# A change to a kernel

A Trainium2 kernel in raw Bass. Each change is traced through the code before it is run; then its result is given, and at the end why.

## The inputs

From the reference program:

~~~python
D_MODEL = 1024
BATCH = 1
SEQ = 1024
DEPTH = 2
GRID_W = 64
CTX_LEN = 256
HEAD_DIM = 64
N_FREQ = HEAD_DIM // 4
RET_HEADS = 4
SWA_Q_HEADS = 8
SWA_KV_HEADS = 2
GDN_HEADS = 4
RET_W = RET_HEADS * HEAD_DIM
SWA_W = SWA_Q_HEADS * HEAD_DIM
SWA_KV_W = SWA_KV_HEADS * HEAD_DIM
GDN_W = GDN_HEADS * HEAD_DIM
MIX_W = RET_W + SWA_W + GDN_W
IN_W = 4 * RET_W + SWA_W + 2 * SWA_KV_W + 4 * GDN_W + 4 * GDN_HEADS
WINDOW = 128
Q_BLOCK = 128
RET_CHUNK = 64
GDN_CHUNK = 64
CONV_W = 3
D_FF = ((8 * D_MODEL + 3 * 256 - 1) // (3 * 256)) * 256
ROPE_BASE = 10000.0
EPS = 1e-6
NEG_INF = -1e30
N_MOD = 6
kernel_name = 'hybrid_parallel_heads_dit_block'
_drawn_inputs = setup_inputs
def setup_inputs(seed: int = 0) -> dict:
    key = jax.random.key(seed)
    ks = jax.random.split(key, 20)
    def nrm(k, shape, scale):
        return jax.random.normal(k, shape, jnp.float32) * scale
    dt = jnp.exp(jax.random.uniform(ks[15], (DEPTH, 2, GDN_HEADS), jnp.float32,
                                    minval=np.log(1e-3), maxval=np.log(1e-1)))
    return {
        'x': nrm(ks[0], (BATCH, SEQ, D_MODEL), 1.0),
        'c': nrm(ks[1], (BATCH, D_MODEL), 1.0),
        'ctx': nrm(ks[2], (BATCH, CTX_LEN, D_MODEL), 1.0),
        'c_ctx': nrm(ks[3], (D_MODEL,), 1.0),
        'ada_w': nrm(ks[4], (DEPTH, D_MODEL, N_MOD * D_MODEL), 0.5 * D_MODEL ** -0.5),
        'ada_b': nrm(ks[5], (DEPTH, N_MOD * D_MODEL), 0.02),
        'norm_mix_w': 1.0 + nrm(ks[6], (DEPTH, D_MODEL), 0.02),
        'norm_ffn_w': 1.0 + nrm(ks[7], (DEPTH, D_MODEL), 0.02),
        'w_in': nrm(ks[8], (DEPTH, D_MODEL, IN_W), D_MODEL ** -0.5),
        'ret_rate': 5.0 + jnp.arange(RET_HEADS, dtype=jnp.float32) + nrm(ks[9], (DEPTH, 2, RET_HEADS), 0.1),
        'ret_norm_w': 1.0 + nrm(ks[10], (DEPTH, RET_W), 0.02),
        'swa_sinks': nrm(ks[11], (DEPTH, SWA_Q_HEADS), 1.0),
        'gdn_conv_w': nrm(ks[12], (DEPTH, CONV_W, 3 * GDN_W), CONV_W ** -0.5),
        'gdn_a_log': jnp.log(jax.random.uniform(ks[13], (DEPTH, 2, GDN_HEADS), jnp.float32,
                                                minval=1.0, maxval=16.0)),
        'gdn_dt_bias': dt + jnp.log(-jnp.expm1(-dt)),
        'gdn_norm_w': 1.0 + nrm(ks[14], (DEPTH, HEAD_DIM), 0.02),
        'w_out': nrm(ks[16], (DEPTH, MIX_W, D_MODEL), MIX_W ** -0.5),
        'w_ffn_in': nrm(ks[17], (DEPTH, D_MODEL, 2 * D_FF), D_MODEL ** -0.5),
        'w_ffn_out': nrm(ks[18], (DEPTH, D_FF, D_MODEL), D_FF ** -0.5),
        'final_norm_w': 1.0 + nrm(ks[19], (D_MODEL,), 0.02),
    }
def setup_inputs(seed=0):
    import zlib
    import numpy as np
    out = dict(_drawn_inputs(seed))
    spreads = {}
    factors = {'norm_mix_w': 7.427,
     'norm_ffn_w': 6.519,
     'ret_norm_w': 8.0,
     'swa_sinks': 8.0,
     'gdn_norm_w': 8.0,
     'final_norm_w': 2.833}
    for name, (base, spread) in spreads.items():
        noise = np.random.default_rng([zlib.crc32(name.encode()), seed]).standard_normal(out[name].shape)
        drawn = base * np.exp(spread * noise) if base else spread * noise
        out[name] = __import__('jax').numpy.asarray(drawn.astype(out[name].dtype))
    for name, factor in factors.items():
        out[name] = (out[name] * factor).astype(out[name].dtype)
    return out
~~~

## The kernel

This version passes the check below. Parts that the changes do not touch are left out, as marked.

~~~python
from contextlib import ExitStack
import numpy as np
import concourse.bass as bass
from concourse import mybir
ALU = mybir.AluOpType
ACT = mybir.ActivationFunctionType
AX = mybir.AxisListType
F32 = mybir.dt.float32
F32R = mybir.dt.float32r
P = 128
DM = 1024
KC = DM // P
# ... lines 13 to 158 left out
def modulation(nc, parts, cs, ada_w, ada_b, norms, ident, mods, x, x_in, x_landed, total):
    slices = token_slices(0)
    with Stage(nc, "ada") as st:
        squares = Squares(st, x, total, [st.sb(f"sq{i}", [P, 512])[:] for i in range(2)], slices)
        m = Modulation(nc, st, lambda name, shape: st.sb(name, [P] + shape)[:], parts, cs, ada_w, ada_b, norms, ident, mods)
        with nc.Block() as block:
# ... lines 165 to 174 left out
            def _(dve):
                m.vector_clear(dve)
                for k in range(KC):
                    for i in range(len(slices)):
                        squares.gather(dve, k, i)
                dve.wait_ge(squares.gathered, (KC - 1) * len(slices))
# ... lines 181 to 266 left out
class Squares:
    def __init__(self, st, x, total, scratch, slices, name="", order=range(KC)):
        self.x, self.total, self.scratch, self.slices, self.order = x, total, scratch, slices, order
        self.squared, self.gathered = st.sem(f"{name}squared"), st.sem(f"{name}gathered")
    def square(self, act, m, s):
# ... lines 272 to 274 left out
        if j >= 2:
            act.wait_ge(self.gathered, j - 1)
        to = self.total[:, t0:t0 + n] if m == 0 else self.scratch[j % 2][:, 0:n]
        act.activation(to, self.x[:, self.order[m], t0:t0 + n], ACT.Square).then_inc(self.squared, 1)
    def gather(self, dve, m, s):
        t0, n = self.slices[s]
        i = m * len(self.slices) + s
        j = i - len(self.slices)
        if m:
            dve.wait_ge(self.squared, i + 1)
            dve.tensor_tensor(self.total[:, t0:t0 + n], self.total[:, t0:t0 + n], self.scratch[j % 2][:, 0:n], ALU.add).then_inc(self.gathered, 1)
# ... lines 286 to 316 left out
        pr, before, after = [[carve("x", [768]) for _ in range(2)] for _ in range(3)]
# ... lines 318 to 786 left out
class TurnedNorm:
# ... lines 788 to 802 left out
    def pe_sums(self, pe, g, gathered, value):
        pe.wait_ge(gathered, value)
# ... lines 805 to 856 left out
def mixed_ffn(nc, layer, lo, x, x_copy, w_out, units, mod, affn, ones, eps, ident, total, ys, yr):
# ... lines 858 to 868 left out
    with Stage(nc, f"ffn{layer}") as st:
# ... lines 870 to 881 left out
        sq_mix = [Squares(st, x, total, spare, [slices[s] for s in early_s], "early_"), Squares(st, x, total, spare, [slices[s] for s in late_s], "late_", second)]
# ... lines 883 to 896 left out
        group = [early_s, late_s]
        gathers = [(KC - 1) * len(g) for g in group]
# ... lines 899 to 902 left out
        def pe_mix(pe, i, m, g):
# ... lines 904 to 911 left out
            for s in group[g]:
                t0, ln = slices[s]
                if q >= 2:
                    pe.wait_ge(free[u][s], q // 2)
                for k in range(KC):
                    f = slice(k * P, (k + 1) * P)
                    mm = three_passes(pe, bank[u][s][:, 0:ln], hi[:, f], lo_w[:, f], mixed_in(0, k)[:, t0:t0 + ln], mixed_in(1, k)[:, t0:t0 + ln],
                                      k == 0, k == KC - 1, {KC: w.used[1], KC + 1: w.used[0]}.get(i) if s == group[g][0] and k == 0 else None)
                    if s == group[g][0] and k == 0:
                        mm.then_inc(m_begun, 1)
                    if g == 1 and k == 4 and q == 0:
                        norm.pe_sums(pe, 0, sq_mix[0].gathered, gathers[0])
                    if g == 1 and k == 4 and q == 1:
                        norm.pe_spread(pe, 0, free[1], MB)
                mm.then_inc(full[u][s], 1)
        def dve_add(dve, i, m, g):
            q = i % KC
            u = q % 2
            dve.wait_ge(x_in[m], 16)
            for s in group[g]:
                t0, ln = slices[s]
                v = 1 if t0 < CTX else 0
                dve.wait_ge(full[u][s], q // 2 + 1)
                dve.scalar_tensor_tensor(x[:, m, t0:t0 + ln], bank[u][s][:, 0:ln], mod[:, 2 * KC + m, v:v + 1], x[:, m, t0:t0 + ln],
                                         ALU.mult, ALU.add).then_inc(free[u][s], 1)
        def act_split(act, n):
            if n < 7:
                act.wait_ge(m_landed[n % 2], n // 2 * 16 + 16)
                act.activation(stored(n)[0], w.raw[1 - n % 2][:], ACT.Copy).then_inc(m_rounded, 1)
            elif n == 7:
                act.wait_ge(m_begun, 7)
                w.round(act, 0, 0, True)
            else:
                act.wait_ge(m_begun, KC + 3)
                w.round(act, 1, 0, True)
        def dve_split(dve, n):
            if n < 7:
                hi, lo_w = stored(n)
                dve.wait_ge(m_rounded, n + 1)
                dve.tensor_tensor(lo_w, w.raw[1 - n % 2][:], hi.bitcast(F32), ALU.subtract).then_inc(m_ready, 1)
            else:
                w.rest(dve, n - 7, 0)
        def splits_beside(i):
            if i < 6:
                return [i + 2]
            return {KC + 2: [8]}.get(i, [])
        def act_mix(act):
            for n in range(2):
                act_split(act, n)
            for i, m, g in passes:
                q = i % KC
                steps = early_steps(q) if g == 1 else []
                if g == 0:
                    for n in splits_beside(i):
                        act_split(act, n)
                for step in steps[:1]:
                    norm.act_round(act, step)
                for j, s in enumerate(group[g]):
                    act.wait_ge(free[q % 2][s], q // 2 + 1)
                    sq_mix[g].square(act, q, j)
                if g == 1 and q == 0:
                    norm.act_root(act, 0)
                for step in steps[1:]:
                    norm.act_round(act, step)
                if g == 1:
                    for n in splits_beside(i):
                        act_split(act, n)
                if i == KC + 4:
                    w.round(act, 0, 1)
            w.round(act, 1, 1)
            norm.act_root(act, 1)
            for step in norm.steps(1):
                norm.act_round(act, step)
        def dve_mix(dve):
            for n in range(2):
                dve_split(dve, n)
            for i, m, g in passes:
                q = i % KC
                steps = early_steps(q) if g == 1 else []
                if g == 0:
                    for n in splits_beside(i):
                        dve_split(dve, n)
# ... lines 994 to 1001 stand in the diff
                    for n in splits_beside(i):
                        dve_split(dve, n)
                if i == KC + 4:
                    w.rest(dve, 0, 1)
            w.rest(dve, 1, 1)
            norm.dve_lay(dve, 1)
            for step in norm.steps(1):
                norm.dve_step(dve, 1, step)
        def pe_first(pe):
            def unit(u, s, summing=False):
                t0, ln = slices[s]
                if s == 0:
                    pe.wait_ge(w.ready[u], MU + 1)
                pe.wait_ge(free[u][s], MB)
                for k in range(KC):
                    if u == 0:
                        pe.wait_ge(h_ready, s * KC + k + 1)
                    f = slice(k * P, (k + 1) * P)
                    begun = w.used[1] if u == 0 and s == 0 and k == 0 else w.used[0] if u == 1 and s == NS - 1 and k == 0 else None
                    mm = three_passes(pe, bank[u][s][:, 0:ln], w.hi[u][:, f], w.lo[u][:, f],
                                      h[0][k][:, t0:t0 + ln], h[1][k][:, t0:t0 + ln], k == 0, k == KC - 1, begun)
                    if summing and k == 4:
                        norm.pe_sums(pe, 1, sq_mix[1].gathered, gathers[1])
                mm.then_inc(full[u][s], 1)
            for s in early_s:
                unit(0, s, s == early_s[-1])
            norm.pe_spread(pe, 1, free[1], MB)
            for s in early_s:
                unit(1, s)
            for s in late_s:
                unit(0, s)
                unit(1, s)
        def pe_up(pe, n, b):
            for u in range(2):
                pe.wait_ge(w.ready[u], n + 1)
                for s, (t0, ln) in enumerate(slices):
                    pe.wait_ge(free[u][s], b)
                    for k in range(KC):
                        f = slice(k * P, (k + 1) * P)
                        mm = three_passes(pe, bank[u][s][:, 0:ln], w.hi[u][:, f], w.lo[u][:, f],
                                          h[0][k][:, t0:t0 + ln], h[1][k][:, t0:t0 + ln], k == 0, k == KC - 1,
                                          w.used[1 - u] if s == 0 and k == 0 else None)
                    mm.then_inc(full[u][s], 1)
        def act_up(act, j, c, n, b, before):
            for s, (t0, ln) in enumerate(slices):
                act.wait_ge(full[0][s], b + 1)
                act.wait_ge(free[1][s], b)
                act.activation(sil[:, t0:t0 + ln], bank[0][s][:, 0:ln], ACT.Silu).then_inc(free[0][s], 1)
            w.round(act, 0, n + 1)
            act.wait_ge(w.used[1], before + 1)
            for s, (t0, ln) in enumerate(slices):
                act.wait_ge(free[1][s], b + 1)
                act.activation(a_hi[:, j, t0:t0 + ln], prod[:, t0:t0 + ln], ACT.Copy).then_inc(a_rounded, 1)
            w.round(act, 1, n + 1)
        def dve_up(dve, j, c, n, b):
            w.rest(dve, 0, n + 1)
            def rest(s):
                t0, ln = slices[s]
                dve.wait_ge(a_rounded, c * NS + s + 1)
                dve.tensor_tensor(a_lo[:, j, t0:t0 + ln], prod[:, t0:t0 + ln], a_hi[:, j, t0:t0 + ln].bitcast(F32),
                                  ALU.subtract).then_inc(a_ready, 1)
            for s, (t0, ln) in enumerate(slices):
                dve.wait_ge(a_ready, c * NS)
                dve.wait_ge(full[1][s], b + 1)
                dve.wait_ge(free[0][s], b + 1)
                dve.tensor_tensor(prod[:, t0:t0 + ln], sil[:, t0:t0 + ln], bank[1][s][:, 0:ln], ALU.mult).then_inc(free[1][s], 1)
                if s >= 1:
                    rest(s - 1)
            rest(NS - 1)
            w.rest(dve, 1, n + 1)
        def pe_down(pe, n, b, js, each, c):
            pe.wait_ge(a_ready, (c - 1) * NS)
            for u in range(2):
                pe.wait_ge(w.ready[u], n + 1)
                wide = each * P
                for e in range(each):
                    i, use = e % 2, b + u * (each // 2) + e // 2
                    for s, (t0, ln) in enumerate(slices):
                        pe.wait_ge(free[i][s], use)
                        for j in range(js):
                            if j == js - 1:
                                pe.wait_ge(a_ready, (c - 1) * NS + s + 1)
                            f = slice(j * wide + e * P, j * wide + (e + 1) * P)
                            mm = three_passes(pe, bank[i][s][:, 0:ln], w.hi[u][:, f], w.lo[u][:, f],
                                              a_hi[:, j, t0:t0 + ln], a_lo[:, j, t0:t0 + ln], j == 0, j == js - 1,
                                              w.used[1 - u] if e == 0 and s == 0 and j == 0 else None)
                        mm.then_inc(full[i][s], 1)
        def dve_down(dve, n, b, m0, each, last):
            behind = None
            for u in range(2):
                for e in range(each):
                    i, use = e % 2, b + u * (each // 2) + e // 2
                    m = m0 + (u * each + e)
                    for s, (t0, ln) in enumerate(slices):
                        v = 1 if t0 < CTX else 0
                        dve.wait_ge(full[i][s], use + 1)
                        xs = x[:, bass.ds(m, 1), t0:t0 + ln].rearrange("p a n -> p (a n)")
                        dve.scalar_tensor_tensor(xs, bank[i][s][:, 0:ln], mod[:, bass.ds(m + 5 * KC, 1), v], xs,
                                                 ALU.mult, ALU.add).then_inc(free[i][s], 1)
                        if last:
                            if behind:
                                squares.gather(dve, *behind)
                            behind = (m, s)
                if not last:
                    w.rest(dve, u, n + 1)
            if last:
                squares.gather(dve, *behind)
        def act_last(act, b, each):
            for u in range(2):
                for e in range(each):
                    i, use = e % 2, b + u * (each // 2) + e // 2
                    for s in range(NS):
                        act.wait_ge(free[i][s], use + 1)
                        squares.square(act, u * each + e, s)
        def act_down(act, n):
            for u in range(2):
                w.round(act, u, n + 1)
        with nc.Block() as block:
            @block.sync
            def _(sp):
                for n, m in enumerate(splits):
                    if n >= 2:
                        sp.wait_ge(m_ready, n - 1)
                    sp.dma_start(w.raw[1 - n % 2][:], w_out[m]).then_inc(w.landed[n - 7] if n >= 7 else m_landed[n % 2], 16)
                with sp.Fori(0, LAST + REST + 1) as n:
                    for u in range(2):
                        sp.wait_ge(w.ready[u], n + MU)
                        sp.dma_start(w.raw[u][:], units[bass.ds(n * 2 + u, 1)].rearrange("a p n -> (a p) n")).then_inc(w.landed[u], 16)
            @block.gpsimd
            def _(pool):
                for u in range(2):
                    pool.wait_ge(m_landed[u], 16)
# ... lines 1134 to 1139 stand in the diff
                act_mix(act)
                with act.Fori(0, NFULL) as g:
                    with act.Fori(0, J) as j:
                        act_up(act, bass.ds(j, 1), g * J + j, g * TURNS + j + MU, g * SETS + j + MB, g * TURNS + MU)
                    with act.Fori(0, 2) as q:
                        act_down(act, g * TURNS + J + q + MU)
                for j in range(REST):
                    act_up(act, bass.ds(j, 1), NFULL * J + j, LAST + j + MU, LSET + j + MB, LAST + MU)
                act_last(act, LSET + REST + MB, 4)
            @block.vector
            def _(dve):
                dve_mix(dve)
                with dve.Fori(0, NFULL) as g:
                    with dve.Fori(0, J) as j:
                        dve_up(dve, bass.ds(j, 1), g * J + j, g * TURNS + j + MU, g * SETS + j + MB)
                    with dve.Fori(0, 2) as q:
                        dve_down(dve, g * TURNS + J + q + MU, g * SETS + J + q * 2 + MB, q * 4, 2, False)
                for j in range(REST):
                    dve_up(dve, bass.ds(j, 1), NFULL * J + j, LAST + j + MU, LSET + j + MB)
                dve_down(dve, LAST + REST + MU, LSET + REST + MB, 0, 4, True)
            @block.tensor
            def _(pe):
                for i, m, g in passes:
                    pe_mix(pe, i, m, g)
                pe_first(pe)
                with pe.Fori(1, J) as j:
                    pe_up(pe, j + MU, j + MB)
                with pe.Fori(0, 2) as q:
                    pe_down(pe, J + q + MU, J + q * 2 + MB, J, 2, J)
                with pe.Fori(1, NFULL) as g:
                    with pe.Fori(0, J) as j:
                        pe_up(pe, g * TURNS + j + MU, g * SETS + j + MB)
                    with pe.Fori(0, 2) as q:
                        pe_down(pe, g * TURNS + J + q + MU, g * SETS + J + q * 2 + MB, J, 2, g * J + J)
                for j in range(REST):
                    pe_up(pe, LAST + j + MU, LSET + j + MB)
                pe_down(pe, LAST + REST + MU, LSET + REST + MB, REST, 4, FC)
T_RK, T_RV, T_NK, T_LT, T_GV = 0, 256, 768, 1280, 1792
T_D, T_KT, T_AT = 2048, 0, 256
T_W = 3072
F_RQ, F_RK = 0, 2
F_D, F_DN, F_RQD, F_GQD, F_GW = 4, 6, 0, 2, 4
F_N = F_D + 2 * F_DN
C_ID, C_LE, C_GE, C_GT, C_LT, C_C0, C_C1, C_DIST = range(8)
def constants():
    l, i = np.arange(P)[:, None], np.arange(P)[None, :]
    same = (l // 64) == (i // 64)
    mats = [l == i, same & (l <= i), same & (l >= i), same & (l > i), same & (l < i),
            (l < 64) & (i >= 0), (l >= 64) & (i >= 0)]
    mats = [m.astype(np.float32) for m in mats] + [(i - l).astype(np.float32)]
    mats = np.stack(mats, 1)
    lc, ic = (np.arange(P) % 64)[:, None], np.arange(64)[None, :]
    tri = np.stack([lc <= ic, lc >= ic], 1).astype(np.float32)
    ksteps = np.stack([P - 1.0 - np.arange(P), np.arange(P) + 0.0], 1).astype(np.float32)
    qsteps = np.broadcast_to(np.stack([np.arange(P) + 1.0, P - np.arange(P) + 0.0]), (P, 2, P)).astype(np.float32)
    rope = np.zeros((TILES, P, 2, 64), np.float32)
    rope[:2, :, 0] = 1.0
    pos = np.arange(LAT)
    freqs = np.float32(10000.0) ** (-np.arange(16, dtype=np.float32) / np.float32(16))
    for axis, at in enumerate((pos // 64, pos % 64)):
        ang = (at.astype(np.float32)[:, None] * freqs).reshape(8, P, 16)
        c, s = np.cos(ang), np.sin(ang)
        rope[2:, :, 0, 32 * axis:32 * axis + 32] = np.concatenate([c, c], -1)
        rope[2:, :, 1, 32 * axis:32 * axis + 32] = np.concatenate([-s, s], -1)
    return mats, tri, ksteps, qsteps, rope
def signals(st, names):
    return {n: st.sem(n) for n in names.split()}
def settle(eng, passed):
    eng.sem_inc(passed, 1)
def meet(nc, layer, proj, rope, small, mats, ksteps, qsteps, pack, inv, feat, tot, us, swq, swk, t0, k_raw, q_first, early):
    with Stage(nc, f"met{layer}") as st:
        dual = lambda n, shape: [st.sb(f"{n}{u}", shape) for u in range(2)]
        vn, xt = dual("vn", [P, 1280]), dual("xt", [P, 4, 2, HD])
        turned = st.sb("turned", [P, 4, 2, HD])
        y = st.sb("y", [P, 4, 32])
        NR = 3
        OFFS = [(0, 0, 1), (0, 2, 3), (1, 1, 0), (1, 3, 2)]
        quarter = lambda b: slice(32 * b, 32 * b + 32)
        inner = lambda b: slice(32 * (b % 2), 32 * (b % 2) + 32)
        chunks = [slice(HD * c, HD * c + HD) for c in range(2)]
# ... lines 1220 to 1566 left out
        S, Sg = st.sb("S", [P, 2, 2, P]), st.sb("Sg", [P, 2, 2, P])
# ... lines 1568 to 2267 left out
def program(nc, x_in, cs, ada_w, ada_b, norm_mix, norm_ffn, w_in, small, sinks, conv_w, mix_norm, w_out, w_ffn,
# ... lines 2269 to 2278 left out
    with ExitStack() as mem:
# ... lines 2280 to 2294 left out
        for layer in range(DEPTH):
# ... lines 2296 to 2298 left out
            if layer == 0:
                total = held.enter_context(nc.sbuf_tensor("total_in", [P, TOK], F32, side="right"))[:]
# ... lines 2301 to 2317 left out
            with Stage(nc, f"o{layer}") as so:
# ... lines 2319 to 2324 left out
                with ExitStack() as outputs:
# ... lines 2326 to 2328 left out
                    total = held.enter_context(nc.sbuf_tensor(f"total{layer}", [P, TOK], F32, side="right"))[:]
# ... lines 2330 to 2388 left out
~~~

## The check

Each version is built for the chip and then run in the instruction-level simulator with its race detector on. The run must end, and the outputs must be finite and agree with the reference within bounds. A version can fail by a data race, a semaphore race, a deadlock, NaN or inf, wrong values, a read of memory that it has not written, or a refusal by the build. The simulator fills memory that was never written with NaN and refuses most reads of bytes that still belong to an earlier tile.

## Change 1, to the kernel above

~~~diff
--- before.py
+++ after.py
@@ -994,8 +994,9 @@
                 dve_add(dve, i, m, g)
                 for step in steps:
                     norm.dve_step(dve, 0, step)
-                for j in range(len(group[g])):
-                    sq_mix[g].gather(dve, q, j)
+                if g == 0:
+                    for j in range(len(group[g])):
+                        sq_mix[g].gather(dve, q, j)
                 if g == 1 and q == 0:
                     norm.dve_lay(dve, 0)
                 if g == 1:
@@ -1134,6 +1135,8 @@
                     pool.sem_inc(weights_first, 1)
                 for m in range(KC):
                     pool.dma_start(x[:, m, lo:TOK], x_copy[:, m, lo:TOK]).then_inc(x_in[m], 16)
+                for q in range(KC):
+                    sq_mix[1].gather(pool, q, 0)
             @block.scalar
             def _(act):
                 act.activation(norm.warm[:], eps[:], ACT.Sqrt)
~~~

### Trace

1. Hunks in order.
   - `dve_mix`: the gather loop over `group[g]` now runs only for `g == 0`. Touched: `total`, `spare`, and the late `squared` and `gathered` semaphores.
   - Pool block: after the eight `x_copy` DMAs, `for q in range(KC): sq_mix[1].gather(pool, q, 0)` is added. Touched: the late columns of `total`, `spare[0]`, `spare[1]`, and the late semaphores, slice index 0 only.

2. Do late gathers keep their count? `gather` does nothing at m=0. At m=1..7 it increments `gathered` once each, 7 in all. The consumer is `norm.pe_sums(pe, 1, sq_mix[1].gathered, gathers[1])`, with `gathers[1] = (KC - 1) * len(late_s)`. With one late slice that is 7, which matches. With two it would be 14, and PE would hang. The definition of `late_s` is in left-out lines. There are 1280 tokens and at most 512 columns per bank, so a full layer probably has three slices. Nothing printed gives `late_s` two, but nothing printed gives it one either, so this stays an open risk.

3. Trips, taking one late slice (j = m - 1).
   - ACT q=0 squares into `total`, `squared`=1. The pool call for q=0 is empty.
   - q=1: ACT writes `spare[0]`, `squared`=2. Pool waits for 2 and adds, `gathered`=1.
   - q=2: ACT writes `spare[1]`, `squared`=3. Pool adds, `gathered`=2.
   - q=3: j=2, ACT waits for `gathered` >= 1 before rewriting `spare[0]`. Pool waits for 4.
   - q=7: j=6, ACT waits for 5. Pool waits for 8, `gathered`=7.

   The scratch reuse is guarded by the gather that read the same slot two trips earlier. Each late semaphore has one incrementing engine, so no wait can be met by a different producer.

4. Can Pool block something that feeds ACT? Ahead of the gathers Pool has its `m_landed` waits and the `x_in` DMAs, and all of them are issued before the first gather wait. ACT's late squares need `free[q % 2][s]` from `dve_add`, which needs `x_in[m]` and PE's `full`. None of these needs a late gather, except ACT's own scratch wait, which Pool serves. No cycle appears in the printed lines.

5. `spare` is shared by both `Squares` objects. Could late square q=1 overwrite a slot that an early gather is still reading? The late object does not wait on the early `gathered`. It waits for `free[1][s]` at the late slice, incremented by a `dve_add` that follows all early gathers on DVE. The Trainium skill states that VectorE is strict FIFO and that a next operation starts after the pipe empties unless it is not held. That remains the same chain as before the edit, because the early gathers stay on DVE. Closed by `act.wait_ge(free[q % 2][s], q // 2 + 1)`.

6. Consecutive Pool gathers read and rewrite the same `total` columns. Gather j waits for square j+1, which guarantees only gathers through j-2, so no semaphore orders j-1 before j. The Trainium skill's GPSIMD page warns of stale reads when a Pool instruction reads partitions that a different core wrote. Each core takes its own 16 partitions and starts N+1 after finishing its share of N. Both operands span the same partitions, so core k rereads only what core k wrote. The hazard named there does not apply.

7. Do later users of `total` or `spare` still follow? PE waits for `gathered` 7 before summing, which also covers ACT's q=0 write through `squared`. If `spare` aliases `sil` or `prod`, ACT's first `sil` write in `act_up` follows `norm.act_root(act, 1)`, and DVE's `prod` write in `dve_up` needs `full[1]`, produced after `pe_sums`. The inside of `act_root` is left out, but its input comes from those sums. Early totals occupy other columns.

8. Is the operand legal on Pool? It is an fp32 add. `total` is an SBUF tensor. GpSimd cannot touch PSUM, and the allocation of `spare` in this stage is left out; `modulation` takes its scratch from `st.sb`. An SBUF `spare` is legal. A shared port with DVE costs time only.

9. What went with the removed DVE gathers? Their `squared` waits kept DVE behind ACT's late squares. DVE next writes `x` in `dve_down`, after PE work that follows `gathered` 7, so ACT's reads of `x` are finished. Consecutive late `dve_add` calls address different chunks.

10. No printed line produces a failure. The riskiest access is Pool's read-modify-write of `total`, closed toward ACT by `dve.wait_ge(self.squared, i + 1)` and toward PE by `pe.wait_ge(gathered, value)`. The remaining doubts are the length of `late_s` and the memory of `spare`. The forecast is a pass.

Verdict before the run: it passes the check (chance of passing: 70 in 100).

### Result

The version failed with a data race.

~~~text
RaceCondition: Single-core race (core 0)
READ(total0) without proper synchronization with prior op WRITE(total0) which is Pool instruction #396, but this READ is only synchronized with Pool instructions through #387.
Prior Instruction I-12017 :  PL TensorTensor wait:S[ffn0_late_squared]>=2 out=[dt.float32@total0_set+768:[[1280, 128], [1, 512]]] in=[dt.float32@total0_set+768:[[1280, 128], [1, 512]], dt.float32@ffn0_sq0_set:[[512, 128], [1, 512]]] op=AluOpType.add  update:S[ffn0_late_gathered]++1
Current Instruction I-12019 :  PL TensorTensor wait:S[ffn0_late_squared]>=3 out=[dt.float32@total0_set+768:[[1280, 128], [1, 512]]] in=[dt.float32@total0_set+768:[[1280, 128], [1, 512]], dt.float32@ffn0_sq1_set:[[512, 128], [1, 512]]] op=AluOpType.add  update:S[ffn0_late_gathered]++1
~~~

## Trying a fix

The current READ, I-12019, is the gather for q=2: it waits for `ffn0_late_squared` >= 3, but reads `total0+768`, which I-12017, the gather for q=1, writes as Pool #396. Pool is known complete only through #387. `squared` 3 comes from an ACT square into the other scratch slot, `ffn0_sq1_set`; `square` waits on `gathered` only at j >= 2, so it orders nothing after `gathered` 1. Step 6 counted this gap, then dismissed it by core ownership. Issue order on Pool is no completion wait. The added line `sq_mix[1].gather(pool, q, 0)` set it off, for every q from 2 to 7. A repair must supply the previous gather's completion. Waiting in the Pool loop leaves the other callers of `gather` alone. The waits 2 and 3 confirm one late slice, so the needed count is q - 1.

~~~diff
--- before.py
+++ after.py
@@ -1137,4 +1137,6 @@
                     pool.dma_start(x[:, m, lo:TOK], x_copy[:, m, lo:TOK]).then_inc(x_in[m], 16)
                 for q in range(KC):
+                    if q >= 2:
+                        pool.wait_ge(sq_mix[1].gathered, q - 1)
                     sq_mix[1].gather(pool, q, 0)
             @block.scalar
~~~

Gather q raises `gathered` to q, so waiting for q - 1 first makes the preceding update of `total` complete before its reread. At q=2 the awaited increment is already issued, and likewise up to q=7, so no cycle arises. The total stays 7 for PE. The remaining risk is a fault hidden behind this one: a reuse of `spare` or `total` in left-out lines, or a different late slice count in layer 1. The printed chains through PE make a pass likely. Chance of passing: 86 in 100.

The patched version passed the check.

The run confirms that the patch removes the race and brings no second fault in either layer; it was not run on a chip. It cures the fault: each add from q = 2 now follows the completion of the previous one, and the late gathers stay on Pool. What it gives up is that Pool may no longer start one of these adds while the one before it is in flight.

## Why change 1 failed

The deciding rule comes from the message: a Pool instruction that reads what an earlier Pool instruction wrote needs a wait or an explicit drain that covers that one's completion, and program order on Pool does not stand in for it. In the passing kernel DVE did these adds, and the square that each add waited for had itself waited for a `free` increment by a `dve_add` queued behind the add before it. With the adds on Pool, that increment no longer follows them. `dve_add` instructions also stood between the adds, and the Trainium skill's VectorE page says that one intervening op removes the stale read.

For the chip it is unsettled: the measured stale read concerns partitions that a different core wrote, while here each core rereads its own.

The trace in hindsight. Step 6 took a page that names different cores as proof that a reread by the same core is ordered. A warning about one case does not establish the other. The Trainium skill's GPSIMD page also says that completion does not hold back the next Pool instruction, and that a write is done only once its data has landed. The printed `square` wait, `j - 1`, lags the gather by two, and `gather` waits only on `squared`, so the missing edge showed before the run. Step 10 then closed that access toward ACT and PE, and left out Pool toward itself, so its sentence that no printed line produces a failure is false.

Step 5 holds, and the printed code gives the same order through PE as well: `norm.pe_sums(pe, 0, sq_mix[0].gathered, gathers[0])` in late pass q = 0 waits for every early gather before PE raises `full[1][s]` for late pass q = 1, and `dve_add` waits for that before it raises `free[1][s]`.

Step 2's doubt about the length of `late_s` is closed by the two `squared` waits in the message, which fit one late slice only, and by the patched version's run to the end. Step 8's doubt closes too: `spare` was accepted as an operand on Pool.

To carry over. When an accumulation moves from VectorE to Pool as back-to-back read-modify-writes of one buffer, check that each add follows, through a wait or an explicit drain, the completion of the one directly before it; a scratch-reuse wait that lags by two does not supply that.
